# A change to a kernel

A Trainium2 kernel in raw Bass. Each change is traced through the code before it is run; then its result is given, and at the end why.

## The inputs

From the reference program:

~~~python
D_MODEL = 2048
BATCH = 1
SEQ = 512
DEPTH = 1
CHUNK = 64
N_MIXERS = 2
HEAD_DIM = 128
N_HEADS = D_MODEL // HEAD_DIM
Q_BLOCK = 128
POOL_WINDOWS = (2, 4, 8, 16)
N_POOL_GROUPS = len(POOL_WINDOWS)
POOL_GROUP = D_MODEL // N_POOL_GROUPS
D_FF = -(-8 * D_MODEL // (3 * 256)) * 256
N_FOX_LAYERS = (DEPTH + N_MIXERS - 1) // N_MIXERS
N_POOL_LAYERS = DEPTH // N_MIXERS
RMS_EPS = 1e-6
NEG_INF = -1e30
kernel_name = "fox_pool_hybrid_encoder"
_drawn_inputs = setup_inputs
def setup_inputs(seed: int = 0) -> dict:
    key = jax.random.key(seed)
    ks = jax.random.split(key, 13)
    f32 = jnp.float32
    D = D_MODEL
    x = jax.random.normal(ks[0], (BATCH, SEQ, D), f32)
    mix_norm_g = 1.0 + 0.02 * jax.random.normal(ks[1], (DEPTH, D), f32)
    ffn_norm_g = 1.0 + 0.02 * jax.random.normal(ks[2], (DEPTH, D), f32)
    fox_w_in = jax.random.normal(ks[3], (N_FOX_LAYERS, D, 3 * D + N_HEADS), f32) * D ** -0.5
    fox_b_f = 2.0 + 0.5 * jax.random.normal(ks[4], (N_FOX_LAYERS, N_HEADS), f32)
    fox_q_norm_g = 1.0 + 0.02 * jax.random.normal(ks[5], (N_FOX_LAYERS, HEAD_DIM), f32)
    fox_k_norm_g = 1.0 + 0.02 * jax.random.normal(ks[6], (N_FOX_LAYERS, HEAD_DIM), f32)
    fox_w_out = jax.random.normal(ks[7], (N_FOX_LAYERS, D, D), f32) * D ** -0.5
    pool_w = jax.random.normal(ks[8], (N_POOL_LAYERS, N_POOL_GROUPS, POOL_GROUP, POOL_GROUP), f32) * POOL_GROUP ** -0.5
    pool_b = 0.01 * jax.random.normal(ks[9], (N_POOL_LAYERS, D), f32)
    pool_scale = 1.0 + 0.02 * jax.random.normal(ks[10], (N_POOL_LAYERS, D), f32)
    ffn_w_gate_up = jax.random.normal(ks[11], (DEPTH, D, 2 * D_FF), f32) * D ** -0.5
    ffn_w_down = jax.random.normal(ks[12], (DEPTH, D_FF, D), f32) * D_FF ** -0.5
    return {"x": x, "mix_norm_g": mix_norm_g, "ffn_norm_g": ffn_norm_g,
            "fox_w_in": fox_w_in, "fox_b_f": fox_b_f, "fox_q_norm_g": fox_q_norm_g,
            "fox_k_norm_g": fox_k_norm_g, "fox_w_out": fox_w_out,
            "pool_w": pool_w, "pool_b": pool_b, "pool_scale": pool_scale,
            "ffn_w_gate_up": ffn_w_gate_up, "ffn_w_down": ffn_w_down}
def setup_inputs(seed=0):
    import zlib
    import numpy as np
    out = dict(_drawn_inputs(seed))
    spreads = {}
    factors = {'mix_norm_g': 4.2, 'ffn_norm_g': 4.006, 'fox_q_norm_g': 7.391, 'fox_k_norm_g': 8.0}
    for name, (base, spread) in spreads.items():
        noise = np.random.default_rng([zlib.crc32(name.encode()), seed]).standard_normal(out[name].shape)
        drawn = base * np.exp(spread * noise) if base else spread * noise
        out[name] = __import__('jax').numpy.asarray(drawn.astype(out[name].dtype))
    for name, factor in factors.items():
        out[name] = (out[name] * factor).astype(out[name].dtype)
    return out
~~~

## The kernel

This version passes the check below. Parts that the changes do not touch are left out, as marked.

~~~python
from contextlib import ExitStack
import numpy as np
import concourse.bass as bass
from concourse import mybir
P = 128
F32 = mybir.dt.float32
F32R = mybir.dt.float32r
ALU = mybir.AluOpType
ACT = mybir.ActivationFunctionType
AX = mybir.AxisListType
EPS = 1e-6
NEG_INF = -1e30
BIG = 3.0e38
def encoder_layer(nc, x, mix_g, ffn_g, w_in, b_f, g_q, g_k, w_out, w_gu, w_down, y):
    S, D = x.shape
    NH = b_f.shape[1]
    HD = g_q.shape[1]
    FF = w_down.shape[0]
# ... lines 19 to 22 left out
    CW = 512
    HW = S // 2
    ND = D // CW
    NP = FF // CW
    QKV = 3 * HD
    assert NT == 4 and KG == 4 and ND == 4 and HD == P and S == CW and NH == 16 and FF % CW == 0
# ... lines 29 to 33 left out
    NSTEP = FF // (2 * P)
    BLOCKS = [8, 7, 7]
    FIRST = [0, 8, 15]
    R_DOWN = NP
    NR = NP + 2 * len(BLOCKS)
    ROUND_K = [8] * NP + [k for k in BLOCKS for _ in range(2)]
    BASE = [sum(2 * k for k in ROUND_K[:r]) for r in range(NR + 1)]
    UNITS = [(r, g, j) for r in range(NR) for g in range(2) for j in range(ROUND_K[r])]
    NU = len(UNITS)
    LANDED, HI_COUNT, T_COUNT = [], [], []
    in_slot, his, ts = [0] * 4, 0, 0
    for n, (r_, g_, j_) in enumerate(UNITS):
        in_slot[n % 4] += 32
        LANDED.append(in_slot[n % 4])
        T_COUNT.append(ts)
        his += 1 + g_
        ts += g_
        HI_COUNT.append(his)
# ... lines 52 to 57 stand in the diff
        def at(name, offset, shape, dt=F32):
            return nc.alloc_sbuf_tensor_at(name, shape, dt, offset=offset)
        def sem(name):
            return ctx.enter_context(nc.semaphore(name))
        AREA_A = 16512
        AREA_W = AREA_A + 8 * 14336
        AREA_S = AREA_W + 57344
        AREA_C = AREA_S + 32768
        a_form = at("a_form", AREA_A, [P, 8, 2, 7, HW], F32R)
        p2_kept = at("p2_kept", AREA_A + 7 * 14336, [P, 2, CW])
        p3_kept = at("p3_kept", AREA_A + 7 * 14336 + 4096, [P, 2, CW])
        x1_piece = at("x1_piece", AREA_A + 7 * 14336 + 8192, [P, 2, CW])
# ... lines 70 to 80 left out
        causal = at("causal", AREA_A + 38912, [P, S])
        causal_r = at("causal_r", AREA_A + 40960, [P, S], F32R)
        junk_dve = at("junk_dve", AREA_A + 43008, [P, 2, HD])
        wf_raw = at("wf_raw", AREA_A + 44032, [P, NK, NH])
        z = at("z", AREA_A + 45056, [P, NT, NH])
        z_abs = at("z_abs", AREA_A + 45312, [P, NT, NH])
        z_log = at("z_log", AREA_A + 45568, [P, NT, NH])
        logf = at("logf", AREA_A + 45824, [P, NT, NH])
        logf_hi = at("logf_hi", AREA_A + 46080, [P, NT, NH], F32R)
        logf_lo = at("logf_lo", AREA_A + 46336, [P, NT, NH], F32R)
# ... lines 91 to 96 stand in the diff
        f_raw = at("f_raw", AREA_W, [P, 4, 4, CW])
        f_lo = at("f_lo", AREA_W, [P, 4, 4, CW], F32R)
        f_hi = at("f_hi", AREA_W + 32768, [P, 3, 4, CW], F32R)
        fa_x = at("fa_x", AREA_W + 32768 + 16384, [P, 8, HW])
        rows = at("rows", AREA_S, [P, ND, NT, CW])
        c_neg = at("c_neg", AREA_S, [P, 2, CW])
        fa_first = at("fa_first", AREA_S, [P, 8, HW])
        fa_a = at("fa_a", AREA_S + 8192, [P, 8, HW])
        c_one = at("c_one", AREA_S + 8192, [P, 2, CW])
        u_two = at("u_two", AREA_S + 12288, [P, 2, CW])
        fa_b = at("fa_b", AREA_S + 24576, [P, 8, HW])
        h_top = at("h_top", AREA_S + 16384, [P, 2, CW])
        h_bot = at("h_bot", AREA_S + 20480, [P, 2, CW])
# ... lines 110 to 118 left out
        junk_act = small("junk_act", [P, 2, CW])
# ... lines 120 to 143 left out
        G = [ctx.enter_context(nc.psum_tensor(f"gemm{i}", [P, CW], F32)) for i in range(4)]
        X = [ctx.enter_context(nc.psum_tensor(f"aux{i}", [P, CW], F32)) for i in range(4)]
# ... lines 146 to 172 left out
        bias_step, bias_done = sem("bias_step"), sem("bias_done")
        oT_hi_done, oT_lo_done = sem("oT_hi_done"), sem("oT_lo_done")
        y_stored = sem("y_stored")
        waited = sem("waited")
        x1_stored = [sem(f"x1_stored{d}") for d in range(ND)]
        piece_ld, piece_added = sem("piece_loaded"), sem("piece_added")
        early_ld = [sem(f"early_piece_loaded{k}") for k in range(3)]
        last_piece_ld = sem("last_piece_loaded")
        xform_tr, xform_read = sem("xform_tr"), sem("xform_read")
        form_step, form_done = sem("form_step"), sem("form_done")
# ... lines 183 to 188 stand in the diff
        p6_read, p5_read, p7_read, p4_read = (sem("p6_read"), sem("p5_read"),
                                              sem("p7_read"), sem("p4_read"))
        c22_done, c12_done = sem("c22_done"), sem("c12_done")
        silu_top, silu_bot, hidden_done = sem("silu_top"), sem("silu_bot"), sem("hidden_done")
        gate_sum = sem("gate_sum")
        hidden_tr, hidden_read = sem("hidden_tr"), sem("hidden_read")
        forms_stored = [sem("forms_stored0"), sem("forms_stored1")]
        first_ld = [sem(f"first_forms_loaded{j}") for j in range(8)]
        second_ld = [sem(f"second_forms_loaded{j}") for j in range(8)]
        down_hi, down_lo = sem("down_hi"), sem("down_lo")
        x1_p1, x1_p2, x3_p3 = sem("x1_p1"), sem("x1_p2"), sem("x3_p3")
# ... lines 200 to 205 left out
        x_cols = x.rearrange("(t p) (d c) -> d p t c", p=P, c=CW)
        y_cols = y.rearrange("(t p) (d c) -> d p t c", p=P, c=CW)
# ... lines 208 to 213 left out
        def wait_product(engine, r, second, nth):
            last = 7 if second else 5
            if nth == last:
                engine.wait_ge(unit_done, BASE[r] + ROUND_K[r] * (2 if second else 1))
            else:
                engine.wait_ge(product_done, 12 * r + (5 if second else 0) + nth + 1)
# ... lines 220 to 228 left out
        for k, (_, add, (r_, g_, j_)) in enumerate(PIECES):
            PIECE_ADD[add] = k
# ... lines 231 to 235 left out
        LOADS_2 = [(0, 0, 0, 4), (0, 1, 2, 9), (0, 2, 5, 10), (0, 3, 6, 11), (0, 4, 7, 12), (0, 5, 7, 12), (0, 6, 9, 16), (1, 0, 10, 17), (1, 1, 11, 17), (1, 2, 10, 18), (1, 3, 13, 18), (1, 4, 14, 21), (1, 5, 15, 24), (1, 6, 18, 26)]
        LOADS = [LOADS_0, LOADS_1, LOADS_2]
        LOAD_AT, SPLIT_AT, SPLIT_NTH = {}, {}, {}
        for b in range(len(BLOCKS)):
            first = BASE[R_DOWN - 1 + 2 * b]
            for g, j, at, split in LOADS[b]:
                LOAD_AT.setdefault(first + at, []).append((b, g, j))
                SPLIT_AT.setdefault(first + split, []).append((b, g, j))
        for n in sorted(SPLIT_AT):
# ... lines 245 to 250 stand in the diff
            def load(pair, j, dst, src):
                if not (fixed(pair) and 2 * pair + j < 2):
                    sp.wait_ge(w_lo_done, 2 * (2 * pair + j - 1))
                sp.dma_start(dst, src).then_inc(w_ld[j % 2], 16)
            w_in_v = w_in[:, 0:3 * D].rearrange("(g k p) (s c) -> g p k s c", k=KU, p=P, c=D)
            w_out_v = w_out.rearrange("(g k p) (d c) -> d g p k c", k=KU, p=P, c=CW)
            def load_in(h, kg):
                for s in range(3):
                    load(2 * h, kg, w_raw[:, kg % 2, :, s * HD:(s + 1) * HD],
                         w_in_v[kg, :, :, s, bass.ts(h, HD)])
            def load_c(h):
                if not (fixed(h) and h == 0):
                    sp.wait_ge(bias_done, h)
                sp.dma_start(c_key[:], dram_c[bass.ds(h, 1), :].broadcast_to((P, S)))\
# ... lines 265 to 281 left out
            with sp.Fori(2, NH) as h:
# ... lines 283 to 285 left out
                    load_in(h, kg)
            def store_x1(d):
                sp.wait_ge(bank_free, B_OUT + NT * (d + 1))
                sp.dma_start(dram_x1[d], rows[:, d]).then_inc(x1_stored[d], 16)
            for d in range(ND):
                for kg in range(KG):
                    load(U_OUT // 2, KG * d + kg, w_raw[:, kg % 2], w_out_v[d, kg])
                    if d == 0:
                        sp.wait_ge(oT_lo_done, 2 * kg + 2)
                        sp.dma_start(rows[:, kg], x_cols[kg]).then_inc(x_ld[kg], 16)
# ... lines 296 to 302 stand in the diff
                if g == 0:
                    sp.dma_start(a_raw[j][:, 0:3], dram_forms[step][:, 0:3]).then_inc(first_ld[j], 16)
                else:
                    sp.dma_start(a_raw[j][:, 3:7], dram_forms[step][:, 3:7]).then_inc(second_ld[j], 16)
            for n in range(NU):
                r, g, j = UNITS[n]
                s = n % 4
                if n in (0, 1):
                    sp.wait_ge(w_lo_done, 2 * (U_OUT + 15 + n))
                elif n in (2, 3):
                    sp.wait_ge(slot_done, 4 * (U_OUT + 13 + n))
                else:
                    sp.wait_ge(unit_done, n - 3)
                if r < R_DOWN:
                    src, col = w_gu_v[j // 2, j % 2], r * CW
                else:
                    step = FIRST[(r - R_DOWN) // 2] + j
                    src, col = w_down_v[step // 2, step % 2], (r - R_DOWN) % 2 * CW
# ... lines 321 to 329 stand in the diff
                for which in LOAD_AT.get(n - 4, []):
                    load_forms(*which)
                if n in PIECE_LOAD:
                    k = PIECE_LOAD[n]
                    d, half = PIECES[k][0]
                    src = dram_x1[d][:, 2 * half:2 * half + 2]
                    if k == 0:
                        for m in range(ND):
                            sp.wait_ge(x1_stored[m], 16)
                        for i in range(2):
                            sp.wait_ge(forms_stored[i], 16 * NP)
                    if k < 3:
                        sp.dma_start(early_piece(k), src).then_inc(early_ld[k], 16)
                    elif k < 7:
                        sp.wait_ge(piece_added, k)
                        sp.dma_start(x1_piece[:], src).then_inc(piece_ld, 16)
                    else:
                        sp.wait_ge(x1_p2, 4)
                        sp.dma_start(p2_kept[:], src).then_inc(last_piece_ld, 16)
# ... lines 349 to 368 left out
        def on_its_own(engine):
            engine.sem_inc(waited, 1)
        @block.gpsimd
        def _(pool):
# ... lines 373 to 381 left out
            def inv_rms(nth, steps, signals):
                pool.wait_ge(sum_done, nth)
                g.tensor_scalar(mean_t[:], ss_sum[:], 1.0 / D, EPS, ALU.mult, ALU.add)\
# ... lines 385 to 387 left out
            def factors(h, t):
                n = NT * h + t
                pool.wait_ge(ssqk_done, n + 1)
                on_its_own(pool)
                g.tensor_scalar(mean_qk[:, t], ss_qk[:, t], rms_sq[:, t:t + 1], EPS,
                                ALU.mult, ALU.add).then_inc(fac_step, 1)
                pool.wait_ge(fac_step, 2 * n + 1)
                on_its_own(pool)
# ... lines 396 to 398 left out
                on_its_own(pool)
                g.tensor_scalar(fac_qk[:, t], inv_qk[:, t], rms_x[:, t:t + 1], None, ALU.mult)\
                    .then_inc(fac_done, 1)
            def bias(h):
# ... lines 403 to 405 left out
                on_its_own(pool)
                g.tensor_copy(c_query[:], c_cols[:, :, bass.ds(h, 1)].rearrange("p t o -> p (t o)"))\
                    .then_inc(bias_step, 1)
                pool.wait_ge(bias_step, 2 * h + 1)
                on_its_own(pool)
                for i in range(NT):
                    last = g.tensor_scalar(bias_t[:, OFF[i]:OFF[i] + P * (i + 1)],
                                           c_key[:, 0:P * (i + 1)], -1.0, c_query[:, i:i + 1],
                                           ALU.mult, ALU.add)
                last.then_inc(bias_step, 1)
                pool.wait_ge(bias_step, 2 * h + 2)
                on_its_own(pool)
# ... lines 418 to 436 left out
            with pool.Fori(2, NH) as h:
# ... lines 438 to 445 left out
            for t in range(2):
                pool.wait_ge(x3_x4, 1)
                pool.wait_ge(p5_p6, t + 1)
                g.tensor_tensor(rows[:, 3, t], rows[:, 3, t], p3_kept[:, t], ALU.add).then_inc(c12_out, 1)
        @block.tensor
        def _(pe):
# ... lines 452 to 458 left out
            def rows_slot(bank, j, k0, t, first, last, width=CW, ks=range(KU), split=None):
                for k in ks:
                    if split:
                        split(k)
                    i = three(bank[:, 0:width],
                              a_hi(k0 + k)[:, bass.ts(t, P)], a_lo(k0 + k)[:, bass.ts(t, P)],
# ... lines 465 to 468 left out
            def transpose_rows(n0, kg):
                for i in range(KU):
                    if n0 + KU * kg + i >= KU:
                        pe.wait_ge(tr_lo, n0 + KU * kg + i - KU + 1)
                    for t in range(NT):
                        last = nc.tensor.transpose(X[i][:, bass.ts(t, P)], rows[:, kg, t, bass.ts(i, P)],
                                                   ident[:])
                    last.then_inc(tr_done, 1)
            def qk_transpose(h, t):
# ... lines 478 to 480 left out
                nc.tensor.transpose(X[0][:, bass.ts(t, P)], qk_raw[:, t, 0:HD], ident[:])
                i = nc.tensor.transpose(X[1][:, bass.ts(t, P)], qk_raw[:, t, HD:2 * HD], ident[:])
                if t == NT - 1:
                    i.then_inc(qk_tr, 1)
            def scores(h):
                pe.wait_ge(qk_lo, 2 * h + 2)
                dst = [X[2][:, 0:128], X[2][:, 128:384], X[3][:, 0:384], X[0][:, 0:512]]
                for i in range(NT):
                    n = P * (i + 1)
                    last = three(dst[i], qT_hi[:, bass.ts(i, P)], qT_lo[:, bass.ts(i, P)],
# ... lines 491 to 493 left out
            def prob_transpose(h):
                pe.wait_ge(prob_done, h + 1)
                for j, dst in enumerate((X[1][:, 0:512], X[2][:, 0:384], X[3][:, 0:256], X[3][:, 256:384])):
                    for i in range(j, NT):
                        last = nc.tensor.transpose(dst[:, bass.ts(i - j, P)],
# ... lines 499 to 516 left out
            def attention(plan, s, h):
                for piece in plan.get(s, ()):
                    if piece[0] == "qk":
                        qk_transpose(h, piece[1])
                    elif piece[0] == "scores":
                        scores(h)
                    elif piece[0] == "prob":
# ... lines 524 to 562 left out
            def in_chunk(h, second=False):
                for kg in range(KG):
                    wait_unit(2 * h, kg)
                    for t in range(NT):
                        s = KG * kg + t
                        if kg == 0:
                            pe.wait_ge(bank_free, NT * (h - 1) + t + 1)
                        rows_slot(G[t], kg, KU * kg, t, kg == 0, kg == KG - 1, QKV)
                        if second and s == 3:
                            forget_sums()
                        if second and s == 5:
                            pe.wait_ge(crow_read, 1)
                            pe.wait_ge(ccol_read, 1)
                        attention(ATTN_SECOND if second else ATTN, s, h - 1)
# ... lines 577 to 590 left out
            in_chunk(1, second=True)
            with pe.Fori(2, NH) as h:
                in_chunk(h)
            def form_transposes(q):
# ... lines 595 to 598 left out
                for half in range(2):
                    for t in range(NT):
                        last = nc.tensor.transpose(bank_d[half][:, bass.ts(t, P)],
                                                   rows[:, d, t, bass.ts(2 * half + i, P)], ident[:])
# ... lines 603 to 618 left out
            def product(n, form, weights, banks, wait_free, last):
                r, g, j = UNITS[n]
                hi, lo = f_hi[:, n % 3, weights], f_lo[:, n % 4, weights]
                for t in range(2):
                    if j == 0:
                        wait_free(r, t)
                    st_hi = a_form[:, j, 0, form, bass.ts(t, P)]
                    st_lo = a_form[:, j, 1, form, bass.ts(t, P)]
# ... lines 627 to 631 left out
                    elif j == ROUND_K[r] - 1:
# ... lines 633 to 646 left out
            def free_p5(r, t):
                if r == 0:
                    pe.wait_ge(xform_read, 16)
                elif r <= R_DOWN:
# ... lines 651 to 659 left out
            def hidden_transposes(r, i):
# ... lines 661 to 665 left out
                for half in range(2):
                    for t in range(NT):
                        src = (h_top if t < 2 else h_bot)[:, t % 2, bass.ts(2 * half + i, P)]
                        last = nc.tensor.transpose(bank_d[half][:, bass.ts(t, P)], src, ident[:])
                    last.then_inc(hidden_tr, 1)
            for n in range(NU):
                r, g, j = UNITS[n]
# ... lines 673 to 696 left out
        def _(act):
            a = nc.scalar
            def split_hi(pair, j, half, in_proj=False, first=False):
                width = QKV if in_proj else CW
# ... lines 701 to 710 left out
            for dst, src in ((gain_rows[0:NK, :], mix_g.rearrange("o (k p) -> (o k) p", p=P)),
# ... lines 712 to 714 left out
                act.dma_start(dst, src).then_inc(gain_ld, 16)
# ... lines 716 to 747 left out
            def prob_split(h):
                for n, (bank, o, w) in enumerate(((X[1], 0, 512), (X[2], 512, 384), (X[3], 896, 384))):
                    act.wait_ge(pT_done, 3 * h + n + 1)
                    a.activation(pT_hi[:, o:o + w], bank[:, 0:w], ACT.Copy).then_inc(pT_hi_done, 1)
            def out_read(h):
                act.wait_ge(o_done, h + 1)
                a.activation(rows_flat[:, bass.ts(h, S)], X[0][:], ACT.Copy).then_inc(o_read, 1)
            def heads_hi(h0, n, u):
                act.wait_ge(slot_done, 4 * (u + 1))
# ... lines 757 to 763 stand in the diff
                        evac(h - 1, 3)
                        if second:
                            act.wait_ge(zabs_done, 1)
                            a.activation(z_log[:], z_abs[:], ACT.Exp, scale=-1.0).then_inc(zexp_done, 1)
                            act.wait_ge(zexp_done, 1)
# ... lines 769 to 774 stand in the diff
                            a.activation(c_rows[:], X[2][0:NH, :], ACT.Copy).then_inc(crow_read, 1)
                        qk_split(h - 1)
                    if s == 6:
# ... lines 778 to 785 stand in the diff
                        heads_hi(4 * g + 2, 2, KG * h + g)
                    if s >= 13:
                        evac(h, s - 13)
            act.wait_ge(gain_T, 1)
            a.activation(gain[:], G[0][:, 0:2 * NK + 2], ACT.Copy).then_inc(gain_done, 1)
            act.wait_ge(gain_done, 1)
            a.activation(gain_q[:], gain[:, 2 * NK:2 * NK + 1], ACT.Copy, scale=float(HD) ** -0.5)
            for half in range(2):
                transposed_hi(0, 0, 2 * half)
                transposed_hi(0, 0, 2 * half + 1)
                if half == 0:
                    act.wait_ge(wf_ld, 16)
                split_hi(0, 0, half, in_proj=True, first=True)
            for kg in range(KG):
                for half in range(2):
                    split_hi(0, kg + 1, half, in_proj=True, first=kg < KG - 1)
                if kg < KG - 1:
                    for i in range(KU):
                        transposed_hi(0, kg + 1, i)
                for t in range(NT):
                    x_squares(kg, t)
            act.wait_ge(rms_done, 1)
# ... lines 808 to 814 stand in the diff
                d, i = q // 2, q % 2
                act.wait_ge(xform_tr, 2 * q + 1)
                if 0 < q < 6:
                    act.wait_ge(aform_lo, q)
                if q >= 6:
                    act.wait_ge(x1_stored[7 - q], 16)
                k = NK + 4 * d + i
                a.activation(fa[:, 0:8:7], bank_d[0][:].rearrange("p (b c) -> p b c", b=2), ACT.Copy,
                             scale=gain[:, k:k + 1]).then_inc(xform_read, 1)
# ... lines 824 to 830 left out
                a.activation(a_form[:, q, 0], fa[:, 0:7], ACT.Copy).then_inc(aform_hi, 1)
            def weights_hi(n):
                r, g, j = UNITS[n]
                if n < 2:
                    act.wait_ge(slot_done, 4 * (U_OUT + 15 + n))
                elif n == 2:
                    act.wait_ge(aform_lo, 6)
                else:
                    act.wait_ge(unit_done, n - 2)
                if g == 0:
# ... lines 841 to 847 stand in the diff
                    if s == 0 and d == 0:
                        evac(NH - 1, 3)
                    if s == 0 and d > 0:
                        x1_squares(d - 1, 3)
                    if s % 2 == 0 and not (d == ND - 1 and s >= 12):
                        split_hi(U_OUT // 2, KG * d + s // 4 + 1, s % 4 // 2)
                    if d == 0:
                        if s == 1:
                            heads_hi(12, 2, U_OUT - 1)
                            heads_hi(14, 1, U_OUT - 1)
# ... lines 858 to 864 left out
                            act.wait_ge(o_done, NH)
                            a.activation(a_hi(NH - 1), X[0][:], ACT.Copy).then_inc(oT_hi_done, 1)
                    for q, at_d, at_s in ((0, 1, 4), (1, 1, 10), (2, 2, 4), (3, 2, 10), (4, 3, 6), (5, 3, 10)):
                        if d == at_d and s == at_s:
                            form_read(q, fa_x)
                    for q, at_d, at_s in ((0, 1, 6), (1, 1, 12), (2, 2, 6), (3, 3, 4), (4, 3, 8), (5, 3, 12)):
                        if d == at_d and s == at_s:
                            form_hi(q, fa_x)
                    if d == ND - 1 and s == 13:
                        weights_hi(0)
# ... lines 875 to 881 stand in the diff
                p1 = u_two if r < R_DOWN else junk_act
                if r < R_DOWN:
                    p2 = c_one
                else:
                    p2 = rows[:, n, 0:2] if b == 0 else p2_kept
                if r == 0:
                    act.wait_ge(x1_stored[1], 16)
                    act.wait_ge(aform_lo, 7)
                elif r < R_DOWN:
                    act.wait_ge(forms_stored[0], 16 * r)
                elif r > R_DOWN:
# ... lines 893 to 900 left out
                if r >= R_DOWN + 2:
                    act.wait_ge(x1_p2, r - R_DOWN - 2)
# ... lines 903 to 948 left out
            def store_forms(r, i):
                step = 2 * (r - 1) + i
                act.wait_ge(form_done, 8 + step + 1)
                act.dma_start(dram_forms[step], (fa_a, fa_b)[i][:, 0:7]).then_inc(forms_stored[i], 16)
# ... lines 953 to 958 left out
            for n in range(NU):
                r, g, j = UNITS[n]
# ... lines 961 to 967 left out
                if n + 2 < NU:
                    weights_hi(n + 2)
                if n + 2 < NU and UNITS[n + 2][1] == 1:
# ... lines 971 to 1002 left out
        def _(dve):
            v = nc.vector
            def split_lo(pair, j, half, width=CW, first=False):
# ... lines 1006 to 1014 left out
            def scaled_lo(out, src, scale, hi):
                return v.scalar_tensor_tensor(out, src, scale, f32(hi), ALU.mult, ALU.subtract)
# ... lines 1017 to 1021 left out
            def row_sums(n):
                dve.wait_ge(ssx_done, NT * ND * (n + 1))
                v.tensor_reduce(ss_sum[:], ss_x[:], AX.X, ALU.add).then_inc(sum_done, 1)
            def evac(h, t, first=False):
                dve.wait_ge(evac_act, NT * h + t + 1)
                if first:
                    if t == 0:
                        dve.wait_ge(bf_ld, 16)
                    v.scalar_tensor_tensor(z[:, t], G[t][:, QKV:QKV + NH], rms_x[:, t:t + 1], b_f_all[:],
                                           ALU.mult, ALU.add).then_inc(z_done, 1)
# ... lines 1032 to 1035 left out
                for s in range(2):
                    qk = qk_raw[:, t, s * HD:(s + 1) * HD]
                    last = v.tensor_tensor_reduce(out=junk_dve[:, s], in0=qk, in1=qk, scale=1.0, scalar=0.0,
                                                  op0=ALU.mult, op1=ALU.add, accum_out=ss_qk[:, t, s:s + 1])
# ... lines 1040 to 1051 left out
            def biased_scores(h):
                dve.wait_ge(bias_done, h + 1)
                on_its_own(dve)
                src = [X[2][:, 0:128], X[2][:, 128:384], X[3][:, 0:384], X[0][:, 0:512]]
                for i in range(NT):
                    if i != 1:
                        dve.wait_ge(score_done, 3 * h + max(i, 1))
                        on_its_own(dve)
                    c = slice(OFF[i], OFF[i] + P * (i + 1))
                    v.tensor_tensor_reduce(out=prob[:, c], in0=src[i], in1=bias_t[:, c], scale=-1.0,
                                           scalar=BIG, op0=ALU.add, op1=ALU.min,
# ... lines 1063 to 1081 left out
                          for half in range(2))
                v.tensor_tensor(lo, rows_flat[:, h0 * S:(h0 + n) * S], f32(hi), ALU.subtract)\
                    .then_inc(oT_lo_done, 1)
            def log_forget():
                dve.wait_ge(z_done, NT)
                v.scalar_tensor_tensor(z_abs[:], z[:], -1.0, z[:], ALU.mult, ALU.max).then_inc(zabs_done, 1)
                dve.wait_ge(zlog_done, 1)
                v.scalar_tensor_tensor(logf[:], z[:], 0.0, z_abs[:], ALU.min, ALU.subtract)\
                    .then_inc(logf_done, 1)
                dve.wait_ge(logf_done, 1)
# ... lines 1092 to 1098 stand in the diff
                        normalise_qk(h - 1, 2)
                        evac(h - 1, 3, first=second)
                        if second:
                            log_forget()
                    if s % 2 == 0:
# ... lines 1104 to 1109 stand in the diff
                            v.tensor_copy(c_cols[:].rearrange("p t h -> p (t h)"), X[3][:, 0:NT * NH])\
                                .then_inc(ccol_read, 1)
                        qk_split(h - 1)
                    if s == (7 if second else 5):
                        biased_scores(h - 1)
                    if s == 8:
                        normalise_prob(h - 1)
                    if s == (11 if second else 10):
                        prob_split(h - 1)
                    if last and s in (6, 9, 13):
                        g = {6: 0, 9: 1, 13: 2}[s]
                        heads_lo(4 * g, 2)
                        heads_lo(4 * g + 2, 2)
                    if s >= 13:
                        evac(h, s - 13)
                    if s >= 14:
                        normalise_qk(h, s - 14)
# ... lines 1127 to 1131 left out
                split_lo(0, 0, half, QKV, first=True)
            for kg in range(KG):
                for half in range(2):
                    split_lo(0, kg + 1, half, QKV, first=kg < KG - 1)
                if kg < KG - 1:
                    for i in range(KU):
                        transposed_lo(0, kg + 1, i)
            row_sums(0)
            for t in range(3):
                evac(0, t, first=True)
# ... lines 1142 to 1148 stand in the diff
                v.tensor_tensor(fa[:, S1], fa[:, A21], fa[:, A22], ALU.subtract).then_inc(form_step, 1)
                v.tensor_tensor(fa[:, S3], fa[:, A11], fa[:, A21], ALU.subtract).then_inc(form_step, 1)
                dve.wait_ge(form_step, 3 * nth + 1)
                v.tensor_tensor(fa[:, S2], fa[:, S1], fa[:, A11], ALU.subtract).then_inc(form_step, 1)
                dve.wait_ge(form_step, 3 * nth + 3)
                v.tensor_tensor(fa[:, S4], fa[:, A12], fa[:, S2], ALU.add).then_inc(form_done, 1)
            def form_sums(q, fa):
                dve.wait_ge(xform_read, 2 * q + 2)
                block_sums(q, fa)
            def form_lo(q, fa):
# ... lines 1159 to 1161 left out
            def x1_add(d, t):
# ... lines 1163 to 1165 left out
                v.tensor_tensor(rows[:, d, t, :], G[t][:], rows[:, d, t, :], ALU.add).then_inc(bank_free, 1)
            def weights_lo(n):
                g = UNITS[n][1]
                dve.wait_ge(f_hi_done, HI_COUNT[n])
                v.tensor_tensor(f_lo[:, n % 4, 0:3 + g], f_raw[:, n % 4, 0:3 + g],
# ... lines 1171 to 1208 left out
            def sums_t1_t3(n):
                dve.wait_ge(f_ld[n % 4], LANDED[n])
                f = f_raw[:, n % 4]
                v.tensor_tensor(f[:, 0:2], f[:, 0:2], f[:, 1:4:2], ALU.add).then_inc(t_step, 1)
            def sums_t2_t4(n):
                f = f_raw[:, n % 4]
                dve.wait_ge(t_step, 3 * T_COUNT[n] + 1)
                v.tensor_tensor(f[:, 3], f[:, 0], f[:, 3], ALU.add).then_inc(t_step, 1)
                dve.wait_ge(t_step, 3 * T_COUNT[n] + 2)
                v.tensor_tensor(f[:, 2], f[:, 3], f[:, 2], ALU.add).then_inc(t_step, 1)
            def weights_lo_halves(n):
                for half in range(2):
                    part = slice(2 * half, 2 * half + 2)
                    dve.wait_ge(f_hi_done, HI_COUNT[n] - 1 + half)
                    i = v.tensor_tensor(f_lo[:, n % 4, part], f_raw[:, n % 4, part],
                                        f32(f_hi[:, n % 3, part]), ALU.subtract)
                i.then_inc(f_lo_done, 1)
            def gate_sums(r):
                dve.wait_ge(p1_read, 2 * r + 2)
                dve.wait_ge(p2_read, 2 * r + 2)
                v.tensor_tensor(c_one[:], c_one[:], u_two[:], ALU.add).then_inc(gate_sum, 1)
            def second_pass_read(r):
                if r == 0:
                    dve.wait_ge(x1_stored[2], 16)
                for t in range(2):
                    wait_product(dve, r, True, t)
                    v.tensor_tensor(u_two[:, t], bank_a[t][:], u_two[:, t], ALU.add).then_inc(p6_read, 1)
# ... lines 1236 to 1239 left out
                for t in range(2):
# ... lines 1241 to 1243 left out
                    v.tensor_tensor(u_two[:, t], bank_b[t][:], u_two[:, t], ALU.add).then_inc(p7_read, 1)
                for t in range(2):
                    dve.wait_ge(p7_read, 2 * r + t + 1)
                    wait_product(dve, r, True, 6 + t)
                    v.tensor_tensor(u_two[:, t], bank_c[t][:], u_two[:, t], ALU.add).then_inc(p4_read, 1)
            def up_top(r):
                for t in range(2):
                    dve.wait_ge(p3_read, 2 * r + t + 1)
                    dve.wait_ge(p5_read, 2 * r + t + 1)
                    v.tensor_tensor(h_top[:, t], h_top[:, t], h_bot[:, t], ALU.add).then_inc(c12_done, 1)
# ... lines 1254 to 1265 left out
            def hidden_sums(r, i):
                step = 2 * (r - 1) + i
                dve.wait_ge(hidden_read, 2 * step + 2)
                block_sums(8 + step, (fa_a, fa_b)[i])
# ... lines 1270 to 1274 left out
            def add_p2(r):
                n = (r - R_DOWN) % 2
                dve.wait_ge(p2_read, 2 * r + 2)
                x1 = rows[:, n, 0:2]
                v.tensor_tensor(x1, x1, p2_kept[:], ALU.add).then_inc(x1_p2, 1)
            def add_p3(r):
                n = (r - R_DOWN) % 2
                dve.wait_ge(p3_read, 2 * r + 2)
                x3 = rows[:, 2 + n, 0:2]
                v.tensor_tensor(x3, x3, p3_kept[:], ALU.add).then_inc(x3_p3, 1)
            def add_p1(r):
# ... lines 1286 to 1291 stand in the diff
                n = (r - R_DOWN) % 2
                dve.wait_ge(p5_read, 2 * r + 2)
                x4 = rows[:, 2 + n, 2:4]
                v.tensor_tensor(x4, x4, junk_act[:], ALU.subtract).then_inc(x4_p1, 1)
            def take_last_p1(r):
                x4 = rows[:, 3, 2:4]
                dve.wait_ge(p5_read, 2 * r)
                dve.wait_ge(p1_read, 2 * r + 2)
                v.tensor_tensor(x4, x4, junk_act[:], ALU.subtract).then_inc(x4_p1, 1)
            def before_last(r):
# ... lines 1302 to 1304 left out
                v.tensor_tensor(x3, x3, x4, ALU.add).then_inc(x3_x4, 1)
# ... lines 1306 to 1310 left out
                v.tensor_tensor(x4, x4, p2_kept[:], ALU.add).then_inc(piece_added, 1)
            def last_products(r):
                for t in range(2):
                    dve.wait_ge(p6_read, 2 * r + t + 1)
                    x2 = rows[:, 1, 2 + t]
                    v.tensor_tensor(x2, x2, p3_kept[:, t], ALU.add).then_inc(x2_p6, 1)
# ... lines 1317 to 1319 left out
                for t in range(2):
# ... lines 1321 to 1323 left out
                    v.tensor_tensor(x4, x4, p3_kept[:, t], ALU.add).then_inc(x4_p5, 1)
                for t in range(2):
# ... lines 1326 to 1330 left out
                    v.tensor_tensor(x2, bank_b[t][:], x2, ALU.add).then_inc(x2_p7, 1)
                for t in range(2):
# ... lines 1333 to 1335 left out
                    v.tensor_tensor(x2, bank_c[t][:], x2, ALU.add).then_inc(c21_out, 1)
            def add_piece(k):
# ... lines 1338 to 1346 left out
                v.tensor_tensor(part, part, piece, ALU.add).then_inc(piece_added, 1)
# ... lines 1348 to 1353 left out
            def add_p7(r):
# ... lines 1355 to 1357 left out
                for t in range(2):
# ... lines 1359 to 1361 left out
                    v.tensor_tensor(x4, bank_b[t][:], x4, ALU.add).then_inc(x4_p7, 1)
                    v.tensor_tensor(x3, bank_b[t][:], x3, ALU.add).then_inc(p7_read, 1)
            def add_p4(r):
                n = (r - R_DOWN) % 2
                for t in range(2):
                    wait_product(dve, r, True, 6 + t)
                    x2 = rows[:, n, 2 + t]
                    v.tensor_tensor(x2, bank_c[t][:], x2, ALU.add).then_inc(p4_read, 1)
            def add_p5(r):
                n = (r - R_DOWN) % 2
                for t in range(2):
# ... lines 1373 to 1375 left out
                    v.tensor_tensor(x2, bank_d[t][:], x2, ALU.add).then_inc(x2_p5, 1)
# ... lines 1377 to 1382 left out
            def last_sums(r):
# ... lines 1384 to 1386 left out
                for t in range(2):
                    dve.wait_ge(p5_read, 2 * r + t + 1)
                    dve.wait_ge(p7_read, 2 * r + t + 1)
                    x3, x4 = rows[:, 2 + n, t], rows[:, 2 + n, 2 + t]
                    v.tensor_tensor(x3, x3, x4, ALU.add).then_inc(c_out, 1)
            def last_bottom(r):
                n = (r - R_DOWN) % 2
                for t in range(2):
                    dve.wait_ge(x2_p5, 2 * (r - R_DOWN) + t + 1)
                    x2, x4 = rows[:, n, 2 + t], rows[:, 2 + n, 2 + t]
                    v.tensor_tensor(x2, x2, x4, ALU.subtract).then_inc(x2_x4, 1)
            x1_add(ND - 1, 3)
            for n in range(NU):
# ... lines 1400 to 1406 stand in the diff
                if n + 1 < NU:
                    if lo_first and UNITS[n + 1][1] == 1:
                        weights_lo_halves(n + 1)
                    else:
                        weights_lo(n + 1)
                if sums and lo_first:
                    sums_t1_t3(n + 2)
                if sums:
                    sums_t2_t4(n + 2)
                if g == 0:
# ... lines 1417 to 1482 left out
def kernel(**inputs):
# ... lines 1484 to 1487 left out
    for name in _INS:
# ... lines 1489 to 1492 left out
        aps[name] = nc.dram_tensor(f"in_{name}", a.shape, mybir.dt.from_np(a.dtype),
                                   kind="ExternalInput").ap()
    shape = arrays["in_x"].shape
    y = nc.dram_tensor("out_y", shape, F32, kind="ExternalOutput").ap()
# ... lines 1497 to 1499 left out
~~~

## The check

Each version is built for the chip and then run in the instruction-level simulator with its race detector on. The run must end, and the outputs must be finite and agree with the reference within bounds. A version can fail by a data race, a semaphore race, a deadlock, NaN or inf, wrong values, a read of memory that it has not written, or a refusal by the build. The simulator fills memory that was never written with NaN and refuses most reads of bytes that still belong to an earlier tile.

## Change 1, to the kernel above

~~~diff
--- before.py
+++ after.py
@@ -52,6 +52,8 @@
     A11, A12, S4, S2, S1, S3, A22, A21 = range(8)
     dram_c = nc.dram_tensor("c_scratch", (NH, S), F32, kind="Internal").ap()
     dram_forms = nc.dram_tensor("forms_scratch", (NSTEP, P, 7, HW), F32, kind="Internal").ap()
+    PRE_FIRST, PRE_END = 2, 2 + FF // CW
+    dram_t = nc.dram_tensor("t_scratch", (PRE_END, 2, 2, P, 4, CW), F32, kind="Internal").ap()
     dram_x1 = nc.dram_tensor("x1_scratch", (ND, P, NT, CW), F32, kind="Internal").ap()
     ctx = ExitStack()
     with ctx:
@@ -91,6 +93,7 @@
         c_rows = at("c_rows", AREA_A + 46592, [NH, S])
         gain_rows = at("gain_rows", AREA_A + 48640, [2 * NK + 2, P])
         act_t = at("act_t", AREA_A + 49152, [P, KG, 2, KU, S], F32R)
+        pre = [at("pre_w", AREA_W + 49152, [P, 4, CW]), at("pre_rows", AREA_S + 24576, [P, 4, CW])]
         w_raw = at("w_raw", AREA_W, [P, 2, KU, CW])
         w_lo = at("w_lo", AREA_W + 16384, [P, 2, KU, CW], F32R)
         w_hi = at("w_hi", AREA_W + 32768, [P, 2, KU, CW], F32R)
@@ -183,6 +186,8 @@
         aform_hi, aform_lo = sem("aform_hi"), sem("aform_lo")
         rms2_done = sem("rms2_done")
         f_ld = [sem(f"f_loaded{s}") for s in range(4)]
+        pre_ld, pre_stored = [sem("pre_loaded0"), sem("pre_loaded1")], [sem("pre_stored0"), sem("pre_stored1")]
+        pre_step = sem("pre_step")
         t_step, f_hi_done, f_lo_done = sem("t_step"), sem("f_hi_done"), sem("f_lo_done")
         unit_done, product_done = sem("unit_done"), sem("product_done")
         p1_read, p2_read, p3_read = sem("p1_read"), sem("p2_read"), sem("p3_read")
@@ -245,6 +250,7 @@
             for s in SPLIT_AT[n]:
                 SPLIT_NTH[s] = len(SPLIT_NTH)
         assert len(SPLIT_NTH) == 2 * NSTEP
+        w_down_v = w_down.rearrange("(g r i p) (c x) -> g i p r c x", r=2, i=2, p=P, c=2)
         block = ctx.enter_context(nc.Block())
         @block.sync
         def _(sp):
@@ -296,7 +302,6 @@
                 if d > 0:
                     store_x1(d - 1)
             w_gu_v = w_gu.rearrange("(g r i p) (c x) -> g i p r c x", r=2, i=2, p=P, c=2)
-            w_down_v = w_down.rearrange("(g r i p) (c x) -> g i p r c x", r=2, i=2, p=P, c=2)
             def load_forms(b, g, j):
                 step = FIRST[b] + j
                 sp.wait_ge(forms_stored[step % 2], 16 * (step // 2 + 1))
@@ -321,9 +326,17 @@
                 if g == 0:
                     sp.dma_start(f_raw[:, s, 0:2], src[:, :, 0, col:col + CW]).then_inc(f_ld[s], 16)
                     sp.dma_start(f_raw[:, s, 2], src[:, 1, 1, col:col + CW]).then_inc(f_ld[s], 16)
-                else:
+                elif r < R_DOWN:
                     for half in range(2):
                         sp.dma_start(f_raw[:, s, 2 * half:2 * half + 2], src[:, half, :, col:col + CW])\
+                            .then_inc(f_ld[s], 16)
+                else:
+                    if r == R_DOWN and j == 0:
+                        for b in range(2):
+                            sp.wait_ge(pre_stored[b], 16 + 16 * NSTEP)
+                    made = dram_t[PRE_FIRST + step // 2, step % 2, (r - R_DOWN) % 2]
+                    for half in range(2):
+                        sp.dma_start(f_raw[:, s, 2 * half:2 * half + 2], made[:, 2 * half:2 * half + 2])\
                             .then_inc(f_ld[s], 16)
                 if n == 3:
                     store_x1(ND - 1)
@@ -757,7 +770,17 @@
                 act.wait_ge(o_read, h0 + n)
                 a.activation(act_t[:, h0 // KU, 0, h0 % KU:h0 % KU + n].rearrange("p h c -> p (h c)"),
                              rows_flat[:, h0 * S:(h0 + n) * S], ACT.Copy).then_inc(oT_hi_done, 1)
-            def in_chunk(h, second=False, last=False):
+            def load_blocks(h, u):
+                act.wait_ge(pre_stored[u % 2], 32 * (h - PRE_FIRST) + 16 * (u // 2) + 16)
+                src = w_down_v[bass.ds(h - PRE_FIRST, 1), u // 2].rearrange("o p r c x -> (o p) r c x")
+                for r in range(2):
+                    act.dma_start(pre[u % 2][:, 2 * r:2 * r + 2], src[:, r, :, u % 2 * CW:(u % 2 + 1) * CW])\
+                        .then_inc(pre_ld[u % 2], 16)
+            def store_sums(h, u):
+                act.wait_ge(pre_step, 12 * (h - PRE_FIRST) + 3 * u + 3)
+                dst = dram_t[bass.ds(h, 1), u // 2, u % 2].rearrange("o p f x -> (o p) f x")
+                act.dma_start(dst, pre[u % 2][:]).then_inc(pre_stored[u % 2], 16)
+            def in_chunk(h, second=False, last=False, sums=False):
                 for s in range(16):
                     kg = s // 4
                     if s == 0:
@@ -769,6 +792,8 @@
                             a.activation(z_abs[:], z_log[:], ACT.Ln, bias=1.0).then_inc(zlog_done, 1)
                     if s % 2 == 0:
                         split_hi(2 * h, kg + 1, s % 4 // 2, in_proj=not (last and kg == 3))
+                    if sums and s in (0, 1, 8):
+                        load_blocks(h, {0: 0, 1: 1, 8: 2}[s])
                     if s == 3:
                         if second:
                             act.wait_ge(c_done, 1)
@@ -778,8 +803,14 @@
                         exps(h - 1)
                     if s == (11 if second else 10):
                         prob_split(h - 1)
+                    if sums and s == 10:
+                        load_blocks(h, 3)
                     if s == (13 if second else 12):
+                        if not (second or sums):
+                            act.wait_ge(pre_stored[1], 16 + 16 * NSTEP)
                         out_read(h - 1)
+                    if sums and s in (5, 8, 13, 14):
+                        store_sums(h, {5: 0, 8: 1, 13: 2, 14: 3}[s])
                     if last and s in (6, 9, 13):
                         g = {6: 0, 9: 1, 13: 2}[s]
                         heads_hi(4 * g, 2, KG * h + g)
@@ -808,7 +839,11 @@
             for t in range(3):
                 evac(0, t)
             in_chunk(1, second=True)
-            with act.Fori(2, NH - 1) as h:
+            for b in range(2):
+                act.sem_inc(pre_stored[b], 16)
+            with act.Fori(PRE_FIRST, PRE_END) as h:
+                in_chunk(h, sums=True)
+            with act.Fori(PRE_END, NH - 1) as h:
                 in_chunk(h)
             in_chunk(NH - 1, last=True)
             def form_read(q, fa):
@@ -841,7 +876,10 @@
                     act.wait_ge(f_ld[n % 4], LANDED[n])
                     a.activation(f_hi[:, n % 3, 0:3], f_raw[:, n % 4, 0:3], ACT.Copy).then_inc(f_hi_done, 1)
                 else:
-                    act.wait_ge(t_step, 3 * T_COUNT[n] + 1)
+                    if r < R_DOWN:
+                        act.wait_ge(t_step, 3 * T_COUNT[n] + 1)
+                    else:
+                        act.wait_ge(f_ld[n % 4], LANDED[n])
                     a.activation(f_hi[:, n % 3, 0:2], f_raw[:, n % 4, 0:2], ACT.Copy).then_inc(f_hi_done, 1)
             for d in range(ND):
                 for s in range(16):
@@ -875,7 +913,8 @@
                     if s >= 13:
                         x1_squares(d, s - 13)
             def weights_hi_rest(n):
-                act.wait_ge(t_step, 3 * T_COUNT[n] + 3)
+                if UNITS[n][0] < R_DOWN:
+                    act.wait_ge(t_step, 3 * T_COUNT[n] + 3)
                 a.activation(f_hi[:, n % 3, 2:4], f_raw[:, n % 4, 2:4], ACT.Copy).then_inc(f_hi_done, 1)
             def read_p1_p2(r):
                 n, b = (r - R_DOWN) % 2, (r - R_DOWN) // 2
@@ -1092,7 +1131,18 @@
                 v.tensor_copy(logf_hi[:], logf[:]).then_inc(logf_hi_done, 1)
                 dve.wait_ge(logf_hi_done, 1)
                 v.tensor_tensor(logf_lo[:], logf[:], f32(logf_hi[:]), ALU.subtract).then_inc(logf_split, 1)
-            def in_chunk(h, second=False, last=False):
+            def pre_sums(h, u):
+                f = pre[u % 2]
+                dve.wait_ge(pre_ld[u % 2], 64 * (h - PRE_FIRST) + 32 * (u // 2) + 32)
+                on_its_own(dve)
+                v.tensor_tensor(f[:, 0:2], f[:, 0:2], f[:, 1:4:2], ALU.add).then_inc(pre_step, 1)
+                dve.wait_ge(pre_step, 12 * (h - PRE_FIRST) + 3 * u + 1)
+                on_its_own(dve)
+                v.tensor_tensor(f[:, 3], f[:, 0], f[:, 3], ALU.add).then_inc(pre_step, 1)
+                dve.wait_ge(pre_step, 12 * (h - PRE_FIRST) + 3 * u + 2)
+                on_its_own(dve)
+                v.tensor_tensor(f[:, 2], f[:, 3], f[:, 2], ALU.add).then_inc(pre_step, 1)
+            def in_chunk(h, second=False, last=False, sums=False):
                 for s in range(16):
                     kg = s // 4
                     if s == 0:
@@ -1104,6 +1154,8 @@
                         split_lo(2 * h, kg + 1, s % 4 // 2, CW if last and kg == 3 else QKV)
                     if s == 0:
                         normalise_qk(h - 1, 3)
+                    if sums and s in (4, 7, 11, 12):
+                        pre_sums(h, {4: 0, 7: 1, 11: 2, 12: 3}[s])
                     if s == 3:
                         if second:
                             dve.wait_ge(c_done, 2)
@@ -1142,7 +1194,9 @@
                 if t > 0:
                     normalise_qk(0, t - 1)
             in_chunk(1, second=True)
-            with dve.Fori(2, NH - 1) as h:
+            with dve.Fori(PRE_FIRST, PRE_END) as h:
+                in_chunk(h, sums=True)
+            with dve.Fori(PRE_END, NH - 1) as h:
                 in_chunk(h)
             in_chunk(NH - 1, last=True)
             def block_sums(nth, fa):
@@ -1286,6 +1340,8 @@
                 n = (r - R_DOWN) % 2
                 dve.wait_ge(p1_read, 2 * r + 2)
                 dve.wait_ge(p2_read, 2 * r + 2)
+                if r >= R_DOWN + 2:
+                    dve.wait_ge(x1_p2, r - R_DOWN - 1)
                 x1 = rows[:, n, 0:2]
                 v.tensor_tensor(x1, x1, junk_act[:], ALU.add).then_inc(x1_p1, 1)
             def take_p1(r):
@@ -1400,7 +1456,7 @@
                 r, g, j = UNITS[n]
                 hidden = 1 <= r <= R_DOWN
                 last = j == ROUND_K[r] - 1
-                sums = n + 2 < NU and UNITS[n + 2][1] == 1
+                sums = n + 2 < NU and UNITS[n + 2][1] == 1 and UNITS[n + 2][0] < R_DOWN
                 lo_first = (g == 0 and j >= ROUND_K[r] - 2) or (g == 1 and j == 0)
                 if sums and not lo_first:
                     sums_t1_t3(n + 2)
~~~

### Trace

1. The hunks in order.
- A DRAM scratch `dram_t` of (PRE_END, 2, 2, P, 4, CW), with `PRE_FIRST, PRE_END = 2, 13`.
- Two 8192-byte SBUF buffers, `pre_w` at AREA_W+49152 and `pre_rows` at AREA_S+24576.
- Five semaphores: two `pre_ld`, two `pre_stored`, and `pre_step`.
- `w_down_v` moves above the block.
- SP reads the down-projection g=1 units from `dram_t`, after two `pre_stored` waits.
- ACT gains `load_blocks`, `store_sums`, a wait before `out_read` and a split Fori.
- `weights_hi` and `weights_hi_rest` drop `t_step` for r >= R_DOWN.
- DVE gains `pre_sums` and the same Fori split.
- `add_p1` gains an `x1_p2` wait.
- `sums` is limited to r < R_DOWN.

2. Sizes and indices. FF = 5632, so NP = 11 and NSTEP = 22. The h loop runs 2..12, 11 trips of 4 units, giving 44 blocks = 22 steps × 2 column halves. The load reads `w_down_v[h-2, u//2]` at columns `u%2*CW`. The store goes to `dram_t[h, u//2, u%2]`. SP reads `dram_t[PRE_FIRST + step // 2, step % 2, (r - R_DOWN) % 2]`. For step 21 and the second half that is [12, 1, 1], written at h=12, u=3. Rows 0 and 1 are never read. The block layout [P, 4, CW] follows the old `f_raw` order: two r halves with two c values each. The indices agree.

3. Counts on `pre_stored`. ACT's `sem_inc` gives 16. At h=2 the u=0 load waits 16 and the u=2 load waits 32, met by the u=0 store at s=5. At h=3, u=0 waits 48 = 16 + 2·16. At h=12, u=2 waits 320+16+16 = 352. The final value is 16 + 22·16 = 368, which is SP's `16 + 16 * NSTEP`. On `pre_ld`, two DMAs add 32 per block and the wait at h=12, u=2 is 640+32+32 = 704, the exact total. No second pair is issued on a semaphore before the earlier block was summed and stored, so partial counts cannot mix. That meets the Trainium skill's warning in its DMA page about two transfers sharing a semaphore.

4. Could the phases block one another? ACT loads at s = 0, 1, 8, 10, and DVE sums at 4, 7, 11, 12. ACT stores at 5, 8, 13, 14. At s=8 the u=2 load stands before the u=1 store, but needs only the u=0 store from s=5. Every ACT store waits for a DVE step of a smaller s. DVE sum u=3 at s=12 needs the ACT load at s=10. `pre_step` rises by 12 per head: at h=12, u=3 the store waits 120+9+3 = 132, the final total. No cycle appears.

5. In-place sums. The first add reads blocks 0, 1 and 1, 3 and writes 0, 1. Block 1 is read for output 0 before it is overwritten, in the same element order as `sums_t1_t3`. The next two adds have `pre_step` waits between them, and the operands are F32 in SBUF on DVE. Legal and ordered.

6. Is `pre_rows` free? It covers rows bytes 24576..32767, heads 12..15 of `rows_flat` at 2048 bytes each. During h=2..12 `out_read(h-1)` writes heads 1..11 only. At h=13 it writes head 12, and the new `act.wait_ge(pre_stored[1], 16 + 16 * NSTEP)` precedes it. The last store of slot 1 has landed by then. Initial readers of rows[:, 3], the transposes and x squares, finish before `rms_done`, which ACT waits for before head 1. Slot 1 closes.

7. Is `pre_w` free? `w_hi` is 16384 bytes from AREA_W+32768, so it ends at AREA_W+49152, where `pre_w` starts. Attention's printed buffers leave it alone. However, `fa_x = at("fa_x", AREA_W + 32768 + 16384, [P, 8, HW])` occupies precisely the same 8192 bytes. ACT writes it by `form_read(0, fa_x)` at d=1, s=4 of the output projection.

8. What orders the last DMA read of `pre_w` before that write? The read is `store_sums(12, 2)`, issued at s=13, raising `pre_stored[0]` from 352 to 368. The last ACT wait on `pre_stored[0]` is for 352, before the h=12, u=2 load. The wait in chunks 13 to 15 names only `pre_stored[1]`. SP's wait for 368 on slot 0 comes at round R_DOWN, long after `form_read`. The printed part of `form_read` waits on `xform_tr`, `aform_lo` and, for q >= 6, `x1_stored`. The left-out lines are unchanged, and so cannot name a new semaphore.

9. Might slot 1's final store imply slot 0's? Both are issued by ACT, u=2 before u=3, but on different semaphores, and the u=3 store waits only on `pre_step`. The Trainium skill's DMA page says completion is not FIFO per issuing engine, though a semaphore write is ordered after earlier writes of the same SDMA engine. With both transfers of 128 partitions on 16 engines, silicon would in practice be covered. That is an implication through engine shape, not a wait on the transfer. The surrounding kernel waits for `x1_stored[1]` and then separately for `x1_stored[0]`, both from SP in order, before reusing each region. A detector that needs each DMA's own semaphore finds ACT writing `fa_x` unordered against the DMA read.

10. Down phase. `LANDED` adds 32 per unit, matching two DMAs of 16. ACT reads `f_raw` after `f_ld`, and DVE's `weights_lo` follows `f_hi_done`, so the landed data is ordered for it. `T_COUNT` for r < R_DOWN counts only earlier g=1 units, so the early sums are unchanged. SP's two waits sit at g=1, j=0 of R_DOWN, before the first `dram_t` read.

11. Removing sums also removes DVE waits that drained earlier DVE writes. `add_p1` gets `x1_p2 >= r - R_DOWN - 1`. At r=R_DOWN+2 that is 1, the count after `add_p2` of the same round, and at the last round 4, the total SP uses. The calling order is in left-out lines. Other DVE pairs that depended on the removed waits cannot be judged from the printed ones.

12. Weighing. Index, count and hang questions close. One access remains without its own ordering: ACT's write of `fa_x` over the last `pre_w` store. The values would very likely still be right, since three heads pass in between, so the forecast is the race detector reporting it, with some room for a detector that lets slot 1's later semaphore cover the earlier store.

Verdict before the run: it fails with a data race (chance of passing: 42 in 100).

### Result

The version passed the check. It also gave the right result on a Trainium2 chip.

## Why change 1 passed

A near version failed with a data race:

~~~text
RaceCondition: Single-core race (core 0)
READ(rows_87) without proper synchronization with prior op WRITE(rows_87) which is DVE instruction #2086, but this READ is only synchronized with DVE instructions through #2085.
Prior Instruction I-14892 : DVE TensorTensor wait:S[p2_read]>=34 out=[dt.float32@rows_87_set+2048:[[8192, 128], [1, 1024]]] in=[dt.float32@rows_87_set+2048:[[8192, 128], [1, 1024]], dt.float32@p2_kept_50_set:[[1024, 128], [1, 1024]]] op=AluOpType.add  update:S[x1_p2]++1
[cut]
~~~

From that version to this one:

~~~diff
--- before.py
+++ after.py
@@ -1341,4 +1341,6 @@
                 dve.wait_ge(p1_read, 2 * r + 2)
                 dve.wait_ge(p2_read, 2 * r + 2)
+                if r >= R_DOWN + 2:
+                    dve.wait_ge(x1_p2, r - R_DOWN - 1)
                 x1 = rows[:, n, 0:2]
                 v.tensor_tensor(x1, x1, junk_act[:], ALU.add).then_inc(x1_p1, 1)
~~~

The weak place is DVE's read of `rows` in `add_p1`. `add_p2` adds into `rows[:, n, 0:2]`; `add_p1` then reads the same bytes. `p1_read` and `p2_read` order the other operands, not that write. The change limits `sums` to `UNITS[n + 2][0] < R_DOWN`, so down rounds lose the `t_step` waits of `sums_t2_t4`. Those waits on DVE's own increments likely ordered `add_p2` before `add_p1` in the earlier kernel.

The line that replaces them is `dve.wait_ge(x1_p2, r - R_DOWN - 1)`. With R_DOWN = 11, it asks for 1 at r = 13 and 4 at r = 16, each the count after that round's `add_p2`.

The near version lacks only this wait. Its message names I-14892, waiting `p2_read>=34`, so 2r + 2 = 34 and r = 16; n = 1, hence element offset 2048 and 1024 elements, `rows[:, 1, 0:2]`. The read was synchronised through #2085, one short of #2086. The cut message omits the reader; it is likely `add_p1`.

The rule is from the message and the Trainium skill's vector-engine page: program order does not make a same-engine read after write safe.

The trace in hindsight. The forecast was wrong. Steps 8, 9 and 12 took it that the last read of `pre_w` needed a wait on its own `pre_stored[0]`. The overlap with `fa_x` is real, but both final stores come from `act.dma_start(dst, pre[u % 2][:])`, with one shape and 128 partitions, so each uses the same 16 engines. ACT later waits for `pre_stored[1]` at `16 + 16 * NSTEP` = 368. The Trainium skill's DMA page says a completing later descriptor of the same queue and engine guarantees that the earlier one finished reading. The hazard is only such a read, so that wait covers it. The "not FIFO" warning quoted in step 9 concerns a later DMA on fewer engines. That the checker uses this same rule is likely, not shown.

Step 11 was sound: it tied the `x1_p2` wait in `add_p1` to the removed DVE waits and counted it as the value after `add_p2` of the same round. It left unsaid only that both touch `rows[:, n, 0:2]`, which the printed `add_p2` and `add_p1` show.

To carry over. When a change drops work from an engine's loop, check which same-engine write and read pairs relied on that work's semaphore waits. When a later store's wait is to cover an earlier store's read of SBUF, compare queue, issue order and engine count before calling it unordered.
